# A change to a kernel

A Trainium2 kernel in Tile for eight cores. Each change is traced through the code before it is run; then its result is given, and at the end why.

## The inputs

From the reference program:

~~~python
D_MODEL = 1024
BATCH = 1
SEQ = 512
DEPTH = 1
CONV_DIM = 1024
CONV_WIDTH = 3
DIFF_HEADS = 8
DIFF_HEAD_DIM = 64
DIFF_V_DIM = 2 * DIFF_HEAD_DIM
Q_BLOCK = 128
N_BUCKETS = 32
MAX_DISTANCE = 128
MEM_LEN = 256
CROSS_HEADS = 4
CROSS_HEAD_DIM = D_MODEL // CROSS_HEADS
PEER_HEADS = 8
N_KEYS = 128
N_EXPERTS = N_KEYS * N_KEYS
PEER_TOPK = 16
PEER_DK = 256
PEER_DK_HALF = PEER_DK // 2
PEER_CHUNK = 128
IN_SPLITS = [CONV_DIM, CONV_DIM, CONV_DIM,
             DIFF_HEADS * 2 * DIFF_HEAD_DIM,
             DIFF_HEADS * 2 * DIFF_HEAD_DIM,
             DIFF_HEADS * DIFF_V_DIM,
             D_MODEL, D_MODEL]
IN_COLS = sum(IN_SPLITS)
kernel_name = "hybrid_conv_diffattn_peer_block"
~~~

The reference program's inputs, by name, type and shape, before any split over the cores:

~~~text
x: bfloat16 [1, 512, 1024]
mem: bfloat16 [1, 256, 1024]
norm_mix_g: bfloat16 [1, 1024]
w_in: bfloat16 [1, 1024, 8192]
conv_w: bfloat16 [1, 3, 1024]
w_conv_out: bfloat16 [1, 1024, 1024]
lambda_q1: bfloat16 [1, 64]
lambda_k1: bfloat16 [1, 64]
lambda_q2: bfloat16 [1, 64]
lambda_k2: bfloat16 [1, 64]
subln_g: bfloat16 [1, 128]
w_attn_out: bfloat16 [1, 1024, 1024]
w_mix_out: bfloat16 [1, 1024, 1024]
rel_bias: bfloat16 [32, 8]
norm_cross_g: bfloat16 [1, 1024]
norm_mem_g: bfloat16 [1, 1024]
w_cq: bfloat16 [1, 1024, 1024]
w_ckv: bfloat16 [1, 1024, 2048]
w_co: bfloat16 [1, 1024, 1024]
norm_ffn_g: bfloat16 [1, 1024]
w_pq: bfloat16 [1, 1024, 2048]
sub_keys: bfloat16 [1, 2, 8, 128, 128]
peer_u: bfloat16 [1, 16384, 1024]
peer_v: bfloat16 [1, 16384, 1024]
final_g: bfloat16 [1024]
~~~

## The kernel

This version passes the check below. Parts that the changes do not touch are left out, as marked.

~~~python
import math
import numpy as np
import concourse.bass as bass
from concourse import mybir
BF = mybir.dt.bfloat16
F16 = mybir.dt.float16
F32 = mybir.dt.float32
U16 = mybir.dt.uint16
I32 = mybir.dt.int32
AF = mybir.ActivationFunctionType
ALU = mybir.AluOpType
AX = mybir.AxisListType
ALL = ("core_a", "core_b", "hbm")
GROUPS = [list(range(8))]
def input_shard_spec():
    return {
        "peer_u": (None, ALL, None),
        "peer_v": (None, ALL, None),
        "rel_bias": (None, ALL),
    }
def _bucket_table():
    d = np.arange(-127, 256)
# ... lines 23 to 28 left out
    for m in range(383):
        if d[m] >= 0:
            oh[b[m], m] += 1.0
            oh[31, m] -= 1.0
        else:
            oh[32, m] = -1e30
    return oh
def kernel(tc, ins, outs):
# ... lines 37 to 41 left out
    def act(o, i, f, **k):
        return nc.scalar.activation(o, i, f, **k)
    def tt(o, a, b, op, e=None):
        return (e or nc.vector).tensor_tensor(o, a, b, op)
    def stt(o, a, s, b, op0, op1, **k):
        return nc.vector.scalar_tensor_tensor(o, a, s, b, op0, op1, **k)
    def ts(o, a, s1, s2, op0, op1=None, e=None, **k):
        if op1 is None:
            return (e or nc.vector).tensor_scalar(o, a, s1, None, op0, **k)
        return (e or nc.vector).tensor_scalar(o, a, s1, s2, op0, op1, **k)
    mm = nc.tensor.matmul
    ident_np = nc.inline_tensor(np.eye(128, dtype=np.float32), name="c_ident")
    oh_np = nc.inline_tensor(_bucket_table(), name="c_oh")
    iota_np = nc.inline_tensor(np.tile(np.repeat(np.arange(128, dtype=np.float16), 16), (128, 1)), name="c_iota")
    slots = []
    for a in range(16):
        nb = 16 if a == 0 else 8 if a == 1 else 5 if a < 4 else 3 if a < 8 else 1
        slots += [(a, b) for b in range(nb)]
    NS = len(slots)
    slotid_np = nc.inline_tensor(np.tile(np.arange(NS, dtype=np.float32), (128, 1)), name="c_slot")
    fscr = nc.dram_tensor("fscr", [1, 384], F32)
    with tc.sbuf_pool(name="P", bufs=1) as P, tc.sbuf_pool(name="W", bufs=8) as W, tc.psum_pool(
        name="ps", bufs=1
    ) as PS:
        def pmm(shape=(128, 512), dt=F32, n="mm"):
            return PS.tile(list(shape), dt, name="mm", tag="mm", bufs=5)
        def ptp(shape, dt):
            return PS.tile(list(shape), dt, name="tp", tag="tp", bufs=2)
        def psm(shape, dt=F32):
            return PS.tile(list(shape), dt, name="sm", tag="sm", bufs=1)
        def w16(shape, dt=BF, n="w16"):
            return W.tile(list(shape), dt, name=n, tag="w16")
        pa_cm = tc.sbuf_pool(name="A", bufs=1)
        A = pa_cm.__enter__()
        def t2(shape, dt, n):
            return A.tile(list(shape), dt, name=n, tag="t2", bufs=6)
        ms_cm = tc.manual_schedule()
        ms_cm.__enter__()
        def gated(ins, dep):
            if dep is not None:
                tc.add_manual_dep(
                    ins.ins,
                    dep.ins.name,
                    mybir.DependencyInfo(mybir.DependencyClass.Sync, mybir.DependencyReason.DATA),
                    reason="load order",
                )
        warm = A.tile([128, 256], BF, name="warm")
        nc.vector.memset(warm[:], 0.0)
        wps = pmm((128, 256))
        for _ in range(14):
            mm(wps[:], warm[:, 0:128], warm[:], start=True, stop=True)
        identf = P.tile([128, 128], F32, name="identf")
        nc.gpsimd.dma_start(out=identf[:], in_=ident_np[:, :])
        gv0 = A.tile([8, 128], BF, name="gv0")
        nc.gpsimd.dma_start(out=gv0[:], in_=ins["norm_mix_g"][0].rearrange("(k p) -> k p", p=128))
        rb = A.tile([33, 1], BF, name="rb")
        nc.vector.memset(rb[:], 1.0)
        nc.gpsimd.dma_start(out=rb[0:32, :], in_=ins["rel_bias"][:, :])
        ohm = A.tile([33, 383], F32, name="ohm")
        nc.gpsimd.dma_start(out=ohm[:], in_=oh_np[:, :])
        xn = [t2([128, 1024], BF, "xn") for _ in range(4)]
        for h in (slice(0, 512), slice(512, 1024)):
            for tb in range(4):
                e = nc.sync if tb < 2 else nc.scalar
                e.dma_start(out=xn[tb][:, h], in_=ins["x"][0, tb * 128 : tb * 128 + 128, h])
        nc.scalar.preload_act_table_set("natural_log_exp_and_others")
        vecs = A.tile([48, 128], BF, name="vecs")
        nc.vector.memset(vecs[:], 0.0)
        for r, n in ((1, "norm_cross_g"), (2, "norm_mem_g"), (3, "norm_ffn_g")):
            nc.gpsimd.dma_start(out=vecs[r * 8 : r * 8 + 8, :], in_=ins[n][0].rearrange("(k p) -> k p", p=128))
        nc.gpsimd.dma_start(out=vecs[32:40, :], in_=ins["final_g"].rearrange("(k p) -> k p", p=128))
        nc.gpsimd.dma_start(out=vecs[40:41, :], in_=ins["subln_g"][:, :])
        for r, n in enumerate(["lambda_q1", "lambda_k1", "lambda_q2", "lambda_k2"]):
            nc.gpsimd.dma_start(out=vecs[44 + r : 45 + r, 0:64], in_=ins[n][:, :])
        onesf = P.tile([128, 128], F32, name="onesf")
        nc.vector.memset(onesf[:], 1.0)
        onesh = P.tile([128, 128], F16, name="onesh")
        nc.vector.memset(onesh[:], 1.0)
        onesb = P.tile([128, 128], BF, name="onesb")
        nc.vector.memset(onesb[:], 1.0)
        epst = P.tile([128, 3], F32, name="epst")
# ... lines 123 to 125 left out
        identb = P.tile([128, 128], BF, name="identb")
        identh = P.tile([128, 128], F16, name="identh")
        nc.vector.tensor_copy(identb[:], identf[:])
        nc.vector.tensor_copy(identh[:], identf[:])
        rbf = A.tile([33, 1], F32, name="rbf")
        nc.vector.tensor_copy(rbf[:], rb[:])
        w_in = w16([128, 8, 8, 128], n="w_in")
        wiv = ins["w_in"][0].rearrange("(k p) (s c) -> p s k c", p=128, s=8)
        def load_in(*ss):
            for s in ss:
                nc.sync.dma_start(out=w_in[:, s], in_=wiv[:, s, :, bass.ds(col0, 128)])
        load_in(3, 4, 5, 1, 2)
        frow = A.tile([1, 383], F32, name="frow")
        hank = A.tile([128, 256], F32, name="hank")
        memw = w16([128, 8192], n="memw")
        xhl = w16([128, 2, 8, 512], F16, n="xhl")
        xhi, xlo = xhl[:, 0], xhl[:, 1]
        def bias_row():
            fps = psm([1, 383])
            mm(fps[:], rbf[:], ohm[:], start=True, stop=True)
            nc.vector.tensor_copy(frow[:], fps[:])
        def rstd_of(o, ss, n, eps):
            act(o, ss, AF.Ln, scale=1.0 / n, bias=epst[:, eps : eps + 1])
            act(o, o, AF.Exp, scale=-0.5)
        vt = P.tile([128, 48], F32, name="vt")
        gm1 = P.tile([128, 8], F32, name="gm1")
        tpv = ptp([128, 8], BF)
        nc.tensor.transpose(tpv[:], gv0[:], identb[0:8, 0:8])
        nc.vector.tensor_copy(gm1[:], tpv[:])
        def proj(s, p=None, lo=True, hi=True):
            p = p or pmm()
            for part, on in ((xhi, hi), (xlo, lo)):
                if on:
                    for k in range(8):
                        mm(
                            p[:],
                            w_in[:, s, k],
                            part[:, k],
                            start=(part is xhi and k == 0),
                            stop=(k == 7 and (part is xlo or not lo)),
                        )
            return p
        ssx = A.tile([128, 4], F32, name="ssx")
        rx = A.tile([128, 4], F32, name="rx")
        R = A.tile([128, 512], F32, name="R")
        R8 = A.tile([128, 512], F32, name="R8")
        R2 = A.tile([128, 512], F32, name="R2")
        def xsq(tb):
            jq = t2([128, 1024], BF, "jq")
            act(jq[:], xn[tb][:], AF.Square, accum_out=ssx[:, tb : tb + 1])
        pq_, pk_ = pmm(), pmm()
        tps_ = {}
        def x_t(k):
            tps_[k] = tp = (ptp, ptp, pmm, pmm)[k % 4]((128, 512), BF)
            for tb in range(4):
                nc.tensor.transpose(tp[:, tb * 128 : tb * 128 + 128], xn[tb][:, k * 128 : k * 128 + 128], identb[:])
        def x_hl(k):
            tp = tps_[k]
            act(xhi[:, k], tp[:], AF.Copy, scale=gm1[:, k : k + 1])
            stt(xlo[:, k], tp[:], gm1[:, k : k + 1], xhi[:, k], ALU.mult, ALU.subtract)
        def qk_hi(p, s_, k):
            mm(p[:], w_in[:, s_, k], xhi[:, k], start=(k == 0), stop=False)
        for k in range(4):
            x_t(k)
            x_hl(k)
        bias_row()
        for k in range(4, 8):
            x_t(k)
            x_hl(k)
            qk_hi(pq_, 3, 2 * k - 8)
            qk_hi(pq_, 3, 2 * k - 7)
        for k in range(8):
            qk_hi(pk_, 4, k)
        nc.sync.dma_start(out=fscr[:, 0:383], in_=frow[:])
        load_in(0)
        nc.sync.dma_start(out=hank[:], in_=bass.AP(fscr[:, :].tensor, 0, [[1, 128], [1, 256]]))
        load_in(6, 7)
        nc.sync.dma_start(out=vecs[41:44, :], in_=ins["conv_w"][0, :, bass.ds(col0, 128)])
        memh = memw[:].bitcast(F16)
        mn = memw[:, 0:2048].rearrange("p (k c) -> p k c", k=2)
        wkv = memw[:, 2048:4096].rearrange("p (s k c) -> p s k c", s=2, k=8)
        mT = memw[:, 4096:6144].rearrange("p (k m) -> p k m", k=8)
        wgf = memw[:, 4096:6144].bitcast(F32).rearrange("p (k c) -> p k c", k=8)
        wgk = memh[:, 6144:7168].rearrange("p (k c) -> p k c", k=8)
        wgv = memh[:, 7168:8192].rearrange("p (k c) -> p k c", k=8)
        wgl = memh[:, 2048:3072].rearrange("p (k c) -> p k c", k=8)
        nc.sync.dma_start(out=mn, in_=ins["mem"][0].rearrange("(k p) c -> p k c", p=128))
        wkvv = ins["w_ckv"][0].rearrange("(k p) (s c) -> p s k c", p=128, s=2)
        for s in range(2):
            nc.sync.dma_start(out=wkv[:, s], in_=wkvv[:, s, :, bass.ds(col0, 128)])
        xo = A.tile([64, 1024], BF, name="xo")
        nc.sync.dma_start(out=xo[:], in_=ins["x"][0, bass.ds(tok0, 64), :])
        keysn = P.tile([128, 2, 128], BF, name="keysn")
        def neww():
            return w16([128, 8, 1024])
        def loadw(t, name, ks=range(0, 8, 2), dep=None, c0=0):
            v = ins[name][0].rearrange("(k p) c -> p k c", p=128)
            for k in ks:
                gated(nc.sync.dma_start(out=t[:, k : k + 2], in_=v[:, k : k + 2, c0 : c0 + 1024]), dep)
        wconv, wattn, wmix, wcq = (neww() for _ in range(4))
        loadw(wconv, "w_conv_out")
        loadw(wattn, "w_attn_out")
        loadw(wmix, "w_mix_out")
        uview = ins["peer_u"][0].rearrange("(i p) d -> p i d", p=128)
        uns = []
        def uload(n, dep=None):
            for _ in range(n):
                un = P.tile([128, 1024], BF, name="un", bufs=4)
                gated(nc.sync.dma_start(out=un[:], in_=uview[:, len(uns), :]), dep)
                uns.append(un[:])
        kr = w16([128, 8192], F16)
        kva = kr[:, 0:6144].rearrange("p (r f) -> p r f", r=8)
        for tb in range(4):
            xsq(tb)
        rstd_of(rx[:], ssx[:], 1024, 0)
        proj(3, pq_, hi=False)
        proj(4, pk_, hi=False)
        rps = psm([128, 512])
        for tb in range(4):
            dgh = A.tile([128, 128], F16, name="dgh", bufs=4)
            dgl = A.tile([128, 128], F16, name="dgl", bufs=4)
            ts(dgh[:], identf[:], rx[:, tb : tb + 1], None, ALU.mult)
            stt(dgl[:], identf[:], rx[:, tb : tb + 1], dgh[:], ALU.mult, ALU.subtract)
            for part, first in ((dgh, True), (dgl, False)):
                mm(rps[:, tb * 128 : tb * 128 + 128], onesh[:], part[:], start=first, stop=not first)
        vv = A.tile([128, 4, 128], F16, name="vv")
        pv_ = pmm((128, 4, 128))
        for tb in range(4):
            for k in range(8):
                mm(pv_[:, tb], xhi[:, k, tb * 128 : tb * 128 + 128], w_in[:, 5, k], start=(k == 0), stop=(k == 7))
        act(R8[:], rps[:], AF.Copy, scale=0.125)
        act(R[:], rps[:], AF.Copy)
        act(R2[:], R[:], AF.Square)
        def hilo(p, r, n):
            f = t2([128, 512], F32, n)
            hi = A.tile([128, 512], F16, name=n + "h")
            lo = A.tile([128, 512], F16, name=n + "l")
            tt(f[:], p[:], r[:], ALU.mult)
            act(hi[:], f[:], AF.Copy)
            tt(lo[:], f[:], hi[:], ALU.subtract)
            return hi, lo
        qh, ql = hilo(pq_, R8, "q")
        kh, kl = hilo(pk_, R, "k")
        for tb in range(4):
            act(vv[:, tb], pv_[:, tb], AF.Copy, scale=rx[:, tb : tb + 1])
        tpv = ptp([128, 48], BF)
        nc.tensor.transpose(tpv[:], vecs[:], identb[0:48, 0:48])
        nc.vector.tensor_copy(vt[:], tpv[:])
        gmix, gcr, gmem, gffn, gfin = (vt[:, 8 * i : 8 * i + 8] for i in range(5))
        subg = P.tile([128, 1], F32, name="subg")
        ts(subg[:], vt[:, 40:41], 0.8, None, ALU.mult)
        lp = P.tile([128, 2], F32, name="lp")
        tt(lp[:, 0:1], vt[:, 44:45], vt[:, 45:46], ALU.mult)
        tt(lp[:, 1:2], vt[:, 46:47], vt[:, 47:48], ALU.mult)
        le = P.tile([128, 2], F32, name="le")
        nlam = P.tile([128, 1], F32, name="nlam")
        def lam():
            lps = psm([128, 2])
            mm(lps[:], onesf[:], lp[:], start=True, stop=True)
            act(le[:], lps[:], AF.Exp)
            tt(nlam[:], le[:, 1:2], le[:, 0:1], ALU.subtract)
            ts(nlam[:], nlam[:], -0.2, None, ALU.add)
        DD = A.tile([128, 256], F32, name="DD")
        nc.vector.tensor_copy(DD[:], hank[:, ::-1])
        snz = P.tile([128, 8, 2, 64], F16, name="snz")
        sng = P.tile([128, 8, 2, 64], F32, name="sng")
        oT = P.tile([128, 512], F16, name="oT")
        rz_ = P.tile([128, 8, 2, 64], F16, name="rz_")
        ro = P.tile([128, 8, 64], F16, name="ro")
        rg = P.tile([128, 8, 2, 64], F32, name="rg")
        def send(cc_, sem, dst, src, pat, kind="rearrange"):
            inc = cc_.remote_dma_broadcast_einops(dst, src, remote_sem=sem, **{kind: pat})
            cc_.wait_inc(sem, inc, acquire=[dst])
        marks = P.tile([1, 8], F32, name="marks")
        nmark = [0]
        def mark():
            nmark[0] += 1
            return nc.gpsimd.memset(marks[:, nmark[0] - 1 : nmark[0]], 0.0)
        ab = {}
        def att_s(i):
            w = (i + 1) * 128
            S = [pmm((128, 512)) for _ in range(2)]
            qs = slice(i * 128, i * 128 + 128)
            nm = A.tile([128, 2], F32, name="nm", bufs=2)
            d = min(w, 256)
            for n, (a, b) in enumerate(((qh, kh), (qh, kl), (ql, kh))):
                for c in range(2):
                    cs = slice(c * 64, c * 64 + 64)
                    mm(S[c][:, 0:w], a[cs, qs], b[cs, 0:w], start=(n == 0), stop=(n == 2))
            ab[i] = S, nm, w, d
        def att_e(i):
            S, nm, w, d = ab[i]
            for c in range(2):
                tt(S[c][:, w - d : w], S[c][:, w - d : w], DD[:, 256 - d :], ALU.add)
            for c in range(2):
                nc.vector.tensor_reduce(nm[:, c : c + 1], S[c][:, 0:w], AX.X, ALU.max, negate=True)
            pe = A.tile([128, 2, 512], F16, name="pe", bufs=2)
            z = A.tile([128, 2], F32, name="z", bufs=2)
            for c in range(2):
                act(pe[:, c, 0:w], S[c][:, 0:w], AF.Exp, bias=nm[:, c : c + 1], accum_out=z[:, c : c + 1])
            ab[i] = pe, z, w
        def att_a(i):
            pe, z, w = ab[i]
            rz = A.tile([128, 3], F32, name="rz", bufs=2)
            nc.vector.reciprocal(rz[:, 0:2], z[:])
            stt(rz[:, 2:3], z[:, 0:1], rz[:, 1:2], nlam[:], ALU.mult, ALU.mult)
            at = A.tile([128, 512], F16, name="at", bufs=2)
            stt(at[:, 0:w], pe[:, 1, 0:w], rz[:, 2:3], pe[:, 0, 0:w], ALU.mult, ALU.add)
            ab[i] = (at, rz)
        def att_p(i):
            at, rz = ab[i]
            tp = ptp([128, 4, 128], F16)
            for j in range(i + 1):
                nc.tensor.transpose(tp[:, j], at[:, j * 128 : j * 128 + 128], identh[:])
            aT = A.tile([128, 4, 128], F16, name="aT", bufs=2)
            act(aT[:, 0 : i + 1], tp[:, 0 : i + 1], AF.Copy)
            ab[i] = (aT, rz)
        def att_v(i):
            aT, rz = ab[i]
            po = psm([128, 128])
            for j in range(i + 1):
                mm(po[:], aT[:, j], vv[:, j], start=(j == 0), stop=(j == i))
            sso = A.tile([128, 1], F32, name="sso", bufs=2)
            jk = A.tile([128, 128], F32, name="jk", bufs=2)
            act(jk[:], po[:], AF.Square, scale=rz[:, 0:1], accum_out=sso[:])
            rstd_of(sso[:], sso[:], 128, 1)
            ab[i] = po, sso, rz
        def att_n(i):
            po, sso, rz = ab[i]
            on = A.tile([128, 128], F16, name="on", bufs=2)
            ts(on[:], po[:], sso[:], rz[:, 0:1], ALU.mult, ALU.mult)
            ab[i] = on
        def att_t(i):
            tp = ptp([128, 128], F16)
            nc.tensor.transpose(tp[:], ab[i][:], identh[:])
            return act(oT[:, i * 128 : i * 128 + 128], tp[:], AF.Copy, scale=subg[:])
        def bl(t):
            return t[:, 0:512].rearrange("p (s t) -> p s t", s=8)
        ssm = A.tile([128, 2], F32, name="ssm")
        rm = A.tile([128, 2], F32, name="rm")
        kvs = P.tile([128, 3, 256], F16, name="kvs")
        Rm = A.tile([128, 256], F32, name="Rm")
        def mem_sq(tb):
            act(t2([128, 1024], BF, "jq")[:], mn[:, tb], AF.Square, accum_out=ssm[:, tb : tb + 1])
        dgm = []
        def mem_rstd():
            rstd_of(rm[:], ssm[:], 1024, 0)
        def mem_dg():
            for tb in range(2):
                dg = A.tile([128, 128], F32, name="dg", bufs=2)
                ts(dg[:], identf[:], rm[:, tb : tb + 1], None, ALU.mult)
                dgm.append(dg)
        def mem_stats():
            rps = psm([128, 256])
            for tb in range(2):
                mm(rps[:, tb * 128 : tb * 128 + 128], onesf[:], dgm[tb][:], start=True, stop=True)
            act(Rm[:], rps[:], AF.Copy)
        def mem_w():
            gb = gmem.unsqueeze(2).to_broadcast([128, 8, 128])
            tt(wgf, wkv[:, 0], gb, ALU.mult, nc.gpsimd)
            nc.gpsimd.tensor_copy(wgk, wgf)
            tt(wgl, wgf, wgk, ALU.subtract, nc.gpsimd)
            tt(wgv, wkv[:, 1], gb, ALU.mult, nc.gpsimd)
        def mem_t(k, e=None):
            tp = ptp([128, 2, 256], BF)
            for j in range(2):
                for tb in range(2):
                    nc.tensor.transpose(
                        tp[:, j, tb * 128 : tb * 128 + 128], mn[:, tb, (k + j) * 128 : (k + j) * 128 + 128], identb[:]
                    )
            if e == "act":
                act(mT[:, k : k + 2], tp[:], AF.Copy)
            else:
                nc.vector.tensor_copy(mT[:, k : k + 2], tp[:])
        def mem_k():
            p = pmm((128, 256))
            for k in range(8):
                mm(p[:], wgk[:, k], mT[:, k], start=(k == 0), stop=False)
                mm(p[:], wgl[:, k], mT[:, k], start=False, stop=(k == 7))
            kf = A.tile([128, 256], F32, name="kf")
            tt(kf[:], p[:], Rm[:], ALU.mult)
            act(kvs[:, 0], kf[:], AF.Copy)
            tt(kvs[:, 1], kf[:], kvs[:, 0], ALU.subtract)
        def mem_v():
            p = pmm((128, 2, 128))
            for mt in range(2):
                ms = slice(mt * 128, mt * 128 + 128)
                for k in range(8):
                    mm(p[:, mt], mT[:, k, ms], wgv[:, k], start=(k == 0), stop=(k == 7))
            for mt in range(2):
                act(kvs[:, 2, mt * 128 : mt * 128 + 128], p[:, mt], AF.Copy, scale=rm[:, mt : mt + 1])
        def half(p, s_, part, ks=range(8), last=False):
            for k in ks:
                mm(p[:], w_in[:, s_, k], part[:, k], start=(part is xhi and k == 0), stop=(last and k == 7))
        gts = [t2([128, 512], F32, "gt") for _ in range(2)]
        def gate(g, p):
            tt(gts[g][:], p[:], R[:], ALU.mult)
            ts(gts[g][:], gts[g][:], -80.0, None, ALU.max)
        def gate2(g):
            act(gts[g][:], gts[g][:], AF.Exp, scale=-1.0)
        def gate3(g):
            act(gts[g][:], gts[g][:], AF.Ln, bias=onesf[:, 0:1])
            act(sng[:, :, g, :], bl(gts[g]), AF.Exp, scale=-1.0)
        p = pmm()
        half(p, 1, xhi)
        half(p, 1, xlo, range(0, 4))
        att_s(0)
        lam()
        mem_w()
        half(p, 1, xlo, range(4, 8), True)
        att_e(0)
        mem_sq(0)
        att_a(0)
        cc = t2([128, 512], F32, "cc")
        tt(cc[:], p[:], R2[:], ALU.mult)
        p = pmm()
        half(p, 2, xhi)
        att_s(1)
        att_e(1)
        half(p, 2, xlo, last=True)
        att_p(0)
        mem_sq(1)
        u = A.tile([128, 514], F32, name="u")
        nc.gpsimd.memset(u[:, 0:2], 0.0)
        tt(u[:, 2:514], p[:], cc[:], ALU.mult)
        cv = t2([128, 512], F32, "cv")
        act(cv[:], u[:, 2:514], AF.Copy, scale=vt[:, 43:44])
        att_s(2)
        att_v(0)
        att_a(1)
        att_e(2)
        p = pmm()
        half(p, 0, xhi)
        att_p(1)
        stt(cv[:], u[:, 1:513], vt[:, 42:43], cv[:], ALU.mult, ALU.add)
        stt(cv[:], u[:, 0:512], vt[:, 41:42], cv[:], ALU.mult, ALU.add)
        att_n(0)
        att_s(3)
        half(p, 0, xlo, last=True)
        att_v(1)
        att_a(2)
        att_e(3)
        att_t(0)
        mem_rstd()
        tt(cv[:], cv[:], R[:], ALU.mult)
        zz = t2([128, 512], F32, "zz")
        tt(zz[:], p[:], cv[:], ALU.mult)
        att_p(2)
        act(snz[:, :, 0, :], bl(zz), AF.Copy)
        att_n(1)
        att_a(3)
        mem_dg()
        g1 = tt(snz[:, :, 1, :], bl(zz), snz[:, :, 0, :], ALU.subtract)
        cx = tc.collective(replica_groups=GROUPS, shared_outs=[rz_[:], ro[:], rg[:], kva], sems=4)
        cc_ = cx.__enter__()
        sz, so, sg_, sk = cc_.sems
        send(cc_, sz, rz_[:].rearrange("p r i t -> p r (i t)"), snz[:].rearrange("p r i t -> p r (i t)"), "R p S f -> S p R f")
        loadw(wcq, "w_cq", (0, 2), mark())
        p6, p7 = pmm(), pmm()
        half(p6, 6, xhi, last=True)
        half(p7, 7, xhi, range(0, 4))
        att_v(2)
        att_t(1)
        half(p7, 7, xhi, range(4, 6))
        att_p(3)
        att_n(2)
        mem_t(0)
        att_v(3)
        gate(0, p6)
        half(p7, 7, xhi, range(6, 8), last=True)
        att_t(2)
        att_n(3)
        mem_t(2)
        gate2(0)
        att_t(3)
        send(cc_, so, ro[:], oT[:].rearrange("p (s t) -> p s t", s=8), "R p S f -> S p R f")
        loadw(wcq, "w_cq", (4, 6), mark())
        gate(1, p7)
        mem_t(4)
        mem_t(6)
        gate2(1)
        H0, H1 = range(0, 4), range(4, 8)
        def seg(ps, w, part, ks, first, last, cts=range(8)):
            pair = isinstance(ps, list)
            for ct in cts:
                o = ps[ct // 4][:, ct % 4] if pair else ps[:, ct]
                for j, k in enumerate(ks):
                    mm(
                        o,
                        w[:, k, ct * 128 : ct * 128 + 128],
                        part[:, k],
                        start=(first and j == 0 and ct % (4 if pair else 8) == 0),
                        stop=(last and j == len(ks) - 1 and ct % (4 if pair else 8) == (3 if pair else 7)),
                    )
        def ppair():
            return [pmm((128, 4, 64)) for _ in range(2)]
        py = pmm((128, 8, 64))
        seg(py, wconv, rz_[:, :, 0], H0, True, False)
        gate3(0)
        gate3(1)
        send(cc_, sg_, rg[:].rearrange("p r i t -> p r (i t)"), sng[:].rearrange("p r i t -> p r (i t)"), "R p S f -> S p R f")
        uload(4, mark())
        mem_stats()
        seg(py, wconv, rz_[:, :, 0], H1, False, False)
        seg(py, wconv, rz_[:, :, 1], H0, False, False)
        mem_k()
        mem_v()
        send(cc_, sk, kva, kvs[:].rearrange("p i m -> p (i m)"), "R p f -> S p R f", "repeat")
        g1 = mark()
        cx.__exit__(None, None, None)
        tp = ptp([128, 8, 64], BF)
        for k in range(8):
            nc.tensor.transpose(tp[:, k], xo[:, k * 128 : k * 128 + 128], identb[0:64, 0:64])
        xoT = P.tile([128, 8, 64], BF, name="xoT")
        act(xoT[:], tp[:], AF.Copy)
        seg(py, wconv, rz_[:, :, 1], H1, False, True)
        pa_cm.__exit__(None, None, None)
        C_cm = tc.sbuf_pool(name="C", bufs=1, reuse_waits="tile")
        C = C_cm.__enter__()
        def c2(n, dt=F32, shape=(128, 8, 64)):
            return C.tile(list(shape), dt, name=n, tag="c2", bufs=4)
        def c1(n, dt=F16, shape=(128, 8, 64)):
            return C.tile(list(shape), dt, name=n, tag="c1", bufs=7)
        wco, una = neww(), neww()
        wpq = C.tile([128, 8, 256], BF, name="wpq")
# ... lines 551 to 562 left out
        hfa = C.tile([128, 8, 8, 64], F16, name="hfa")
        hx = tc.collective(replica_groups=GROUPS, shared_outs=[hfa[:]], sems=1)
        hc_ = hx.__enter__()
        UT = [w16([128, 8, 8, 128]), w16([128, 8, 8, 128])]
        udone = [0]
        def utr(n, e=None, alloc=None, more=False, later=None):
            for _ in range(n):
                i = udone[0]
                if i == 16:
                    return
                udone[0] += 1
                tp = (alloc or (pmm if more and i % 5 > 1 else ptp))((128, 8, 128), BF)
                for k in range(8):
                    nc.tensor.transpose(tp[:, k], uns[i][:, k * 128 : k * 128 + 128], identb[:])
                if later is not None:
                    later.append((UT[i // 8][:, i % 8], tp))
                elif e == "act" or (e is None and i % 2):
                    act(UT[i // 8][:, i % 8], tp[:], AF.Copy)
                else:
                    nc.vector.tensor_copy(UT[i // 8][:, i % 8], tp[:])
        def lin2(ps, w, hi, lo, first=True, mid=None):
            if lo is not None:
                seg(ps, w, hi, H0, first, False)
                seg(ps, w, hi, H1, False, False)
                if mid:
                    mid()
                hi, first = lo, False
            seg(ps, w, hi, range(8), first, True, H0)
            seg(ps, w, hi, range(8), first, True, H1)
        def b8(v, n=8):
            return v.unsqueeze(1).to_broadcast([128, n, 64])
        def b64(v):
            return v.unsqueeze(2).to_broadcast([128, v.shape[1], 64])
        def halves():
            return (slice(0, 4), slice(4, 8))
        def split(f, n, outh=None):
            hi = c1(n + "h")
            lo = c1(n + "l")
            return hi, lo
        def sqsum(px):
            sq = c1("sq", BF)
            for h in halves():
                act(sq[:, h], px[h.start // 4][:], AF.Square)
            def mid():
                ss = psm([128, 64])
                for k in range(8):
                    mm(ss[:], onesb[:], sq[:, k], start=(k == 0), stop=(k == 7))
                mid.ss = ss
            return mid
# ... lines 612 to 622 left out
        for h in halves():
            tt(m1[:, h], m1[:, h], m2[:, h], ALU.add)
            tt(mgl[:, h], m1[:, h], mgh[:, h], ALU.subtract)
        px1 = ppair()
        for h in halves():
            mm(px1[h.start // 4][:], identb[:], xoT[:, h], start=True, stop=False)
        lin2(px1, wmix, mgh, mgl, first=False)
        hcf = c2("hcf")
        hch = c1("hch")
# ... lines 632 to 634 left out
        for h in halves():
            tt(hcf[:, h], px1[h.start // 4][:], b64(gcr[:, h]), ALU.mult)
            tt(hcl[:, h], hcf[:, h], hch[:, h], ALU.subtract)
        mid = sqsum(px1)
        utr(1, "act")
        x1h = c1("x1h")
        x1l = c1("x1l")
        for h in halves():
            act(x1h[:, h], px1[h.start // 4][:], AF.Copy)
        for h in halves():
            tt(x1l[:, h], px1[h.start // 4][:], x1h[:, h], ALU.subtract)
        rc = C.tile([128, 64], F32, name="rc")
        def mid_c():
            mid()
            act(rc[:], mid.ss[:], AF.Ln, scale=1.0 / 1024, bias=epst[:, 0:1])
            act(rc[:], rc[:], AF.Exp, scale=-0.5, bias=epst[:, 2:3])
        pcq = ppair()
        lin2(pcq, wcq, hch, hcl, mid=mid_c)
# ... lines 653 to 657 left out
        for h in halves():
            tt(cqf[:, h], pcq[h.start // 4][:], b8(rc[:], 4), ALU.mult)
            tt(cql[:, h], cqf[:, h], cqh[:, h], ALU.subtract)
        utr(1, "act")
        Sx = [pmm((128, 256)), pmm((128, 256))]
        ex = c2("ex", F32, (128, 2, 256))
        pxn = c1("pxn", F16, (128, 2, 256))
# ... lines 665 to 679 left out
        nmx = C.tile([128, 2], F32, name="nmx")
        zx = C.tile([128, 2], F32, name="zx")
        for hl in range(2):
            nc.vector.tensor_reduce(nmx[:, hl : hl + 1], Sx[hl][:], AX.X, ALU.max, negate=True)
            act(ex[:, hl], Sx[hl][:], AF.Exp, bias=nmx[:, hl : hl + 1], accum_out=zx[:, hl : hl + 1])
        for hl in range(2):
            nc.vector.reciprocal(zx[:, hl : hl + 1], zx[:, hl : hl + 1])
            ts(pxn[:, hl], ex[:, hl], zx[:, hl : hl + 1], None, ALU.mult)
        coT = c1("coT")
        pT = c1("pT", F16, (128, 2, 2, 128))
        def xpt(hl):
            tp = ptp([128, 2, 128], F16)
            for mt in range(2):
                nc.tensor.transpose(tp[:, mt], pxn[:, hl, mt * 128 : mt * 128 + 128], identh[:])
            act(pT[:, hl], tp[:], AF.Copy)
        pcos = []
        def xpv(hl):
            if not pcos:
                pcos.append(pmm((128, 8, 64)))
            pco = pcos[0]
            for hp in range(2):
                for dt in range(2):
                    kt = 4 * hl + 2 * hp + dt
                    for mt in range(2):
                        mm(
# ... lines 705 to 711 left out
        keysT = C.tile([128, 2, 128], BF, name="keysT")
        for h in halves():
            mm(px2[h.start // 4][:], identh[:], x1h[:, h], start=True, stop=False)
            mm(px2[h.start // 4][:], identh[:], x1l[:, h], start=False, stop=False)
        late = []
        utr(1, alloc=psm, later=late)
        utr(1, alloc=pmm, later=late)
        xpt(0)
        xpt(1)
        act(late[0][0], late[0][1][:], AF.Copy)
        nc.vector.tensor_copy(late[1][0], late[1][1][:])
        xpv(0)
        utr(1, "act")
        xpv(1)
        uload(4)
        seg(px2, wco, coT, H0, False, False)
        seg(px2, wco, coT, H1, False, True)
        xg = c2("xg")
        mid = sqsum(px2)
        for h in halves():
            tt(xg[:, h], px2[h.start // 4][:], b64(gffn[:, h]), ALU.mult)
        tp = ptp([128, 2, 128], BF)
        for c in range(2):
            nc.tensor.transpose(tp[:, c], keysn[:, c], identb[:])
        nc.vector.tensor_copy(keysT[:], tp[:])
        x2s = P.tile([128, 8, 64], F32, name="x2s")
        hfh = c1("hfh")
        rf = C.tile([128, 64], F32, name="rf")
# ... lines 740 to 749 left out
        for h in halves():
            act(x2s[:, h], px2[h.start // 4][:], AF.Copy)
        utr(16, more=True)
        actt = w16([128, 16, 512])
        qf = C.tile([128, 4, 2, 128], F16, name="qf")
        sc = C.tile([128, 8, 128], F32, name="sc")
        def query(q):
            p = pmm((128, 2, 128))
            for c in range(2):
                for k in range(8):
                    mm(
                        p[:, c],
                        wpq[:, k, c * 128 : c * 128 + 128],
                        hfa[:, :, k, q * 16 : q * 16 + 16],
                        start=(k == 0),
                        stop=(k == 7),
                    )
            return act(qf[:, q], p[:], AF.Copy)
        def scores(q):
            p = psm((128, 2, 128))
            for c in range(2):
                mm(p[:, c], qf[:, q, c], keysT[:, c], start=True, stop=True)
            act(sc[:, 2 * q : 2 * q + 2], p[:], AF.Copy)
        v16 = C.tile([128, 8, 16], F32, name="v16")
        i16 = C.tile([128, 8, 16], U16, name="i16")
        def top_keys(g0):
            gs = (g0, g0 + 1)
            s2 = [C.tile([128, 128], F32, name="s2", bufs=4) for _ in gs]
            for g in gs:
                nc.vector.max(v16[:, g, 0:8], sc[:, g])
            for n, g in enumerate(gs):
                nc.vector.match_replace(s2[n][:], v16[:, g, 0:8], sc[:, g], -3.0e38)
            for n, g in enumerate(gs):
                nc.vector.max(v16[:, g, 8:16], s2[n][:])
            for n, g in enumerate(gs):
                nc.vector.max_index(i16[:, g, 0:8], v16[:, g, 0:8], sc[:, g])
                nc.vector.max_index(i16[:, g, 8:16], v16[:, g, 8:16], s2[n][:])
        last_act = [None]
        def umm(lo, hi):
            for i in range(lo, hi):
                p = pmm((128, 4, 8, 16))
                for k in range(8):
                    mm(
                        p[:],
                        UT[i // 8][:, i % 8, k],
                        hfa[:, :, k, :].rearrange("p r (q t) -> p q r t", q=4),
                        start=(k == 0),
                        stop=(k == 7),
                    )
                last_act[0] = act(actt[:, i], p[:].rearrange("p q r t -> p (q r t)"), AF.Gelu)
        v4 = v16[:].rearrange("p (h c) k -> p h c k", c=2)
        i4 = C.tile([128, 4, 2, 16], F32, name="i4")
        cand = C.tile([128, 4, NS], F32, name="cand")
        ce = C.tile([128, 4, NS], F32, name="ce")
        tsv = C.tile([128, 4, 16], F32, name="tsv")
        tci = C.tile([128, 4, 16], U16, name="tci")
        sg = C.tile([128, 4, 16], F32, name="sg")
        ebase = C.tile([128, 16], F32, name="ebase")
        nc.vector.memset(ebase[:], math.e)
        tcf = C.tile([128, 4, 16], F32, name="tcf")
        sel = C.tile([128, 4, 16], F32, name="sel")
        zs = C.tile([128, 4], F32, name="zs")
        selh = C.tile([128, 4, 16, 3], F16, name="selh")
        seli = C.tile([128, 4, 3, 16], I32, name="seli")
        selr = C.tile([64, 8, 48], F16, name="selr")
        selT = C.tile([128, 3, 64], F16, name="selT")
        def top_pairs(pr, mid=None):
            qs = slice(pr * 2, pr * 2 + 2)
            nc.vector.tensor_copy(i4[:, qs], i16[:].rearrange("p (h c) k -> p h c k", c=2)[:, qs])
            ts(i4[:, qs, 0], i4[:, qs, 0], 128.0, None, ALU.mult)
            off = 0
            for a0, na, nb in ((0, 1, 16), (1, 1, 8), (2, 2, 5), (4, 4, 3), (8, 8, 1)):
                def sl(t):
                    return t[:, qs, off : off + na * nb].rearrange("p h (a b) -> p h a b", b=nb)
                def av(t):
                    return t[:, qs, 0, a0 : a0 + na].unsqueeze(3).to_broadcast([128, 2, na, nb])
                def bv(t):
                    return t[:, qs, 1, 0:nb].unsqueeze(2).to_broadcast([128, 2, na, nb])
# ... lines 828 to 831 left out
            s3 = {h: C.tile([128, NS], F32, name="s3", bufs=2) for h in hs}
# ... lines 833 to 838 left out
            for h in hs:
                nc.vector.max_index(tci[:, h, 0:8], tsv[:, h, 0:8], cand[:, h])
                nc.vector.max_index(tci[:, h, 8:16], tsv[:, h, 8:16], s3[h][:])
            tt(sg[:, qs], tsv[:, qs], tsv[:, qs, 0:1].to_broadcast([128, 2, 16]), ALU.subtract)
            tt(sg[:, qs], ebase[:].unsqueeze(1).to_broadcast([128, 2, 16]), sg[:, qs], ALU.pow, nc.gpsimd)
            nc.vector.tensor_copy(tcf[:, qs], tci[:, qs])
            for h in hs:
                if mid and h == hs[1]:
                    mid()
                for k in range(16):
                    jk2 = C.tile([128, NS], F32, name="jk2", bufs=6)
# ... lines 850 to 868 left out
        def sel_send(pr):
            send(
                gc_,
                gc_.sems[4 + pr],
                selr[pr * 32 : pr * 32 + 32],
                selh[:, 2 * pr : 2 * pr + 2].rearrange("p q k j -> p q (k j)"),
                "R (S t) q f -> S (q t) R f",
            )
        def sel_t(pr):
            ps_ = slice(pr * 32, pr * 32 + 32)
            tps = ptp([128, 3, 32], F16)
            sv = selr[:].rearrange("p r (k j) -> p (r k) j", j=3)
            for j in range(3):
                nc.tensor.transpose(tps[:, j], sv[ps_, :, j], identh[ps_, ps_])
            act(selT[:, :, ps_], tps[:], AF.Copy)
# ... lines 884 to 887 left out
        def onehots(q):
            o = ohb[:, q % 2]
            qs = slice(q * 16, q * 16 + 16)
            for j in range(2):
                tt(o[:, j], iota[:], selT[:, j, qs].unsqueeze(1).to_broadcast([128, 128, 16]), ALU.is_equal)
            tt(o[:, 0], o[:, 0], selT[:, 2, qs].unsqueeze(1).to_broadcast([128, 128, 16]), ALU.mult)
        def gmm(q):
            o = ohb[:, q % 2]
            for t0, n, al in ((0, 4, ptp), (4, 4, ptp), (8, 4, pmm), (12, 4, pmm)):
                pg = al((128, n, 128), F32)
                for r in range(n):
                    t = t0 + r
                    mm(pg[:, r], o[:, 1, :, t], o[:, 0, :, t], start=True, stop=True)
                act(
                    Gown[:, q].rearrange("p c i t -> p (c i) t")[:, :, t0 : t0 + n],
                    pg[:].rearrange("p q e -> p e q"),
                    AF.Copy,
                )
        def wmul(q, i0=0, i1=16):
            a3 = actt[:, i0:i1, q * 128 : q * 128 + 128].rearrange("p i (r t) -> p i r t", r=8)
            tt(a3, a3, Grecv[:, q, :, i0:i1].rearrange("p r i t -> p i r t"), ALU.mult)
        def vmm(q, half, mid=None):
            for d0 in range(half * 4, half * 4 + 4, 2):
                p = pmm((128, 2, 128))
# ... lines 912 to 925 left out
        def gsend(q, cc_=None, sem=None):
            send(
                cc_ or gc_,
                sem or gc_.sems[q],
                Grecv[:, q].rearrange("p r i t -> p r (i t)"),
                Gown[:, q].rearrange("p c i t -> p c (i t)"),
                "R p S f -> S p R f",
            )
        gq = query(0)
        slot = C.tile([128, NS], F32, name="slot")
        nc.sync.dma_start(out=slot[:], in_=slotid_np[:, :])
        iota = C.tile([128, 128, 16], F16, name="iota")
# ... lines 938 to 940 left out
        for half in range(2):
# ... lines 942 to 984 left out
        def ysend(q):
            send(yc, yc.sems[q], yw[:, 1, q], yw[:, 0, q], "R p S f -> S p R f")
# ... lines 987 to 990 left out
        def fin_a(q):
            qs = slice(q * 16, q * 16 + 16)
            py = psm([128, 8, 16])
            mm(py[:], identf[:], x2s[:, :, qs], start=True, stop=False)
            for r in range(8):
                mm(py[:], identb[:], yw[:, 1, q, r], start=False, stop=(r == 7))
            sq = C.tile([128, 8, 16], BF, name="sqf", bufs=2)
            act(sq[:], py[:], AF.Square)
            xf = C.tile([128, 8, 16], F16, name="xf", bufs=2)
            tt(xf[:], py[:], gfin.unsqueeze(2).to_broadcast([128, 8, 16]), ALU.mult)
            fs[q] = sq, xf
        xall = c2("xall", F32, (128, 8, 48))
        def fin_r(q):
            qs = slice(q * 16, q * 16 + 16)
            yr = c2("yr", F32, (128, 128))
            nc.vector.tensor_reduce(yr[:], yw[:, 1, q].rearrange("p r f -> p f r"), AX.X, ALU.add)
            tt(xall[:, :, qs], yr[:].rearrange("p (k t) -> p k t", k=8), x2s[:, :, qs], ALU.add)
        def fin_x(q, n):
            qs = slice(q * 16, q * 16 + n)
            sq = c1("sq0", BF, (128, 8, n))
            act(sq[:], xall[:, :, qs], AF.Square)
            xf = c1("xf0", F16, (128, 8, n))
            tt(xf[:], xall[:, :, qs], gfin.unsqueeze(2).to_broadcast([128, 8, n]), ALU.mult)
            fs[q] = sq, xf
        def fin_b(q, n=16):
# ... lines 1016 to 1020 left out
            r = C.tile([n, 1], F32, name="rfin%d" % q)
# ... lines 1022 to 1029 left out
        def fin_o(dst, q, n, dep=None):
            gated(nc.sync.dma_start(out=dst, in_=fa[q * 32 : q * 32 + n]), dep)
# ... lines 1032 to 1058 left out
~~~

## The check

Each version is built for the chip and then run in the instruction-level simulator with its race detector on. The run must end, and the outputs must be finite and agree with the reference within bounds. A version can fail by a data race, a semaphore race, a deadlock, NaN or inf, wrong values, a read of memory that it has not written, or a refusal by the build. The simulator fills memory that was never written with NaN and refuses most reads of bytes that still belong to an earlier tile. Tile gives a tile its slot at its first write; tiles of one tag take their slots in the order in which the code first writes them, while other ready work may be reordered; a deadlock over slots is found when the kernel is built.

## Change 1, to the kernel above

~~~diff
--- before.py
+++ after.py
@@ -3,6 +3,7 @@
 import concourse.bass as bass
 from concourse import mybir
 BF = mybir.dt.bfloat16
+F32R = mybir.dt.float32r
 F16 = mybir.dt.float16
 F32 = mybir.dt.float32
 U16 = mybir.dt.uint16
@@ -138,8 +139,14 @@
         frow = A.tile([1, 383], F32, name="frow")
         hank = A.tile([128, 256], F32, name="hank")
         memw = w16([128, 8192], n="memw")
-        xhl = w16([128, 2, 8, 512], F16, n="xhl")
-        xhi, xlo = xhl[:, 0], xhl[:, 1]
+        xr = w16([128, 8, 512], F32R, n="xr")
+        w32 = w16([128, 4, 8, 128], F32R, n="w32")
+        wslot = {3: 0, 4: 1, 5: 2, 1: 3, 2: 0, 0: 1, 6: 2, 7: 3}
+        def wcast(s_, e):
+            if e is nc.scalar:
+                act(w32[:, wslot[s_]], w_in[:, s_], AF.Copy)
+            else:
+                e.tensor_copy(w32[:, wslot[s_]], w_in[:, s_])
         def bias_row():
             fps = psm([1, 383])
             mm(fps[:], rbf[:], ohm[:], start=True, stop=True)
@@ -152,19 +159,6 @@
         tpv = ptp([128, 8], BF)
         nc.tensor.transpose(tpv[:], gv0[:], identb[0:8, 0:8])
         nc.vector.tensor_copy(gm1[:], tpv[:])
-        def proj(s, p=None, lo=True, hi=True):
-            p = p or pmm()
-            for part, on in ((xhi, hi), (xlo, lo)):
-                if on:
-                    for k in range(8):
-                        mm(
-                            p[:],
-                            w_in[:, s, k],
-                            part[:, k],
-                            start=(part is xhi and k == 0),
-                            stop=(k == 7 and (part is xlo or not lo)),
-                        )
-            return p
         ssx = A.tile([128, 4], F32, name="ssx")
         rx = A.tile([128, 4], F32, name="rx")
         R = A.tile([128, 512], F32, name="R")
@@ -181,21 +175,28 @@
                 nc.tensor.transpose(tp[:, tb * 128 : tb * 128 + 128], xn[tb][:, k * 128 : k * 128 + 128], identb[:])
         def x_hl(k):
             tp = tps_[k]
-            act(xhi[:, k], tp[:], AF.Copy, scale=gm1[:, k : k + 1])
-            stt(xlo[:, k], tp[:], gm1[:, k : k + 1], xhi[:, k], ALU.mult, ALU.subtract)
-        def qk_hi(p, s_, k):
-            mm(p[:], w_in[:, s_, k], xhi[:, k], start=(k == 0), stop=False)
+            if k % 2:
+                ts(xr[:, k], tp[:], gm1[:, k : k + 1], None, ALU.mult)
+            else:
+                act(xr[:, k], tp[:], AF.Copy, scale=gm1[:, k : k + 1])
+        def half(p, s_, ks=range(8)):
+            for k in ks:
+                mm(p[:], w32[:, wslot[s_], k], xr[:, k], start=(k == 0), stop=(k == 7))
         for k in range(4):
             x_t(k)
             x_hl(k)
         bias_row()
+        wcast(3, nc.vector)
+        wcast(5, nc.gpsimd)
         for k in range(4, 8):
             x_t(k)
             x_hl(k)
-            qk_hi(pq_, 3, 2 * k - 8)
-            qk_hi(pq_, 3, 2 * k - 7)
-        for k in range(8):
-            qk_hi(pk_, 4, k)
+            half(pq_, 3, range(2 * k - 8, 2 * k - 6))
+        wcast(4, nc.vector)
+        half(pk_, 4)
+        wcast(1, nc.gpsimd)
+        wcast(2, nc.gpsimd)
+        wcast(0, nc.gpsimd)
         nc.sync.dma_start(out=fscr[:, 0:383], in_=frow[:])
         load_in(0)
         nc.sync.dma_start(out=hank[:], in_=bass.AP(fscr[:, :].tensor, 0, [[1, 128], [1, 256]]))
@@ -233,13 +234,13 @@
                 un = P.tile([128, 1024], BF, name="un", bufs=4)
                 gated(nc.sync.dma_start(out=un[:], in_=uview[:, len(uns), :]), dep)
                 uns.append(un[:])
-        kr = w16([128, 8192], F16)
+        kr = w16([128, 8192], F16, n="kr")
         kva = kr[:, 0:6144].rearrange("p (r f) -> p r f", r=8)
         for tb in range(4):
             xsq(tb)
         rstd_of(rx[:], ssx[:], 1024, 0)
-        proj(3, pq_, hi=False)
-        proj(4, pk_, hi=False)
+        pv_ = pmm()
+        half(pv_, 5)
         rps = psm([128, 512])
         for tb in range(4):
             dgh = A.tile([128, 128], F16, name="dgh", bufs=4)
@@ -249,10 +250,6 @@
             for part, first in ((dgh, True), (dgl, False)):
                 mm(rps[:, tb * 128 : tb * 128 + 128], onesh[:], part[:], start=first, stop=not first)
         vv = A.tile([128, 4, 128], F16, name="vv")
-        pv_ = pmm((128, 4, 128))
-        for tb in range(4):
-            for k in range(8):
-                mm(pv_[:, tb], xhi[:, k, tb * 128 : tb * 128 + 128], w_in[:, 5, k], start=(k == 0), stop=(k == 7))
         act(R8[:], rps[:], AF.Copy, scale=0.125)
         act(R[:], rps[:], AF.Copy)
         act(R2[:], R[:], AF.Square)
@@ -266,8 +263,13 @@
             return hi, lo
         qh, ql = hilo(pq_, R8, "q")
         kh, kl = hilo(pk_, R, "k")
-        for tb in range(4):
-            act(vv[:, tb], pv_[:, tb], AF.Copy, scale=rx[:, tb : tb + 1])
+        vT = t2([128, 512], F16, "vT")
+        tt(vT[:], pv_[:], R[:], ALU.mult)
+        def v_t():
+            tp = ptp([128, 4, 128], F16)
+            for tb in range(4):
+                nc.tensor.transpose(tp[:, tb], vT[:, tb * 128 : tb * 128 + 128], identh[:])
+            act(vv[:], tp[:], AF.Copy)
         tpv = ptp([128, 48], BF)
         nc.tensor.transpose(tpv[:], vecs[:], identb[0:48, 0:48])
         nc.vector.tensor_copy(vt[:], tpv[:])
@@ -414,9 +416,6 @@
                     mm(p[:, mt], mT[:, k, ms], wgv[:, k], start=(k == 0), stop=(k == 7))
             for mt in range(2):
                 act(kvs[:, 2, mt * 128 : mt * 128 + 128], p[:, mt], AF.Copy, scale=rm[:, mt : mt + 1])
-        def half(p, s_, part, ks=range(8), last=False):
-            for k in ks:
-                mm(p[:], w_in[:, s_, k], part[:, k], start=(part is xhi and k == 0), stop=(last and k == 7))
         gts = [t2([128, 512], F32, "gt") for _ in range(2)]
         def gate(g, p):
             tt(gts[g][:], p[:], R[:], ALU.mult)
@@ -427,72 +426,71 @@
             act(gts[g][:], gts[g][:], AF.Ln, bias=onesf[:, 0:1])
             act(sng[:, :, g, :], bl(gts[g]), AF.Exp, scale=-1.0)
         p = pmm()
-        half(p, 1, xhi)
-        half(p, 1, xlo, range(0, 4))
+        half(p, 1)
         att_s(0)
         lam()
+        wcast(6, nc.scalar)
         mem_w()
-        half(p, 1, xlo, range(4, 8), True)
         att_e(0)
-        mem_sq(0)
+        v_t()
         att_a(0)
         cc = t2([128, 512], F32, "cc")
         tt(cc[:], p[:], R2[:], ALU.mult)
         p = pmm()
-        half(p, 2, xhi)
+        half(p, 2)
         att_s(1)
         att_e(1)
-        half(p, 2, xlo, last=True)
         att_p(0)
-        mem_sq(1)
         u = A.tile([128, 514], F32, name="u")
         nc.gpsimd.memset(u[:, 0:2], 0.0)
         tt(u[:, 2:514], p[:], cc[:], ALU.mult)
         cv = t2([128, 512], F32, "cv")
         act(cv[:], u[:, 2:514], AF.Copy, scale=vt[:, 43:44])
+        p = pmm()
+        half(p, 0)
         att_s(2)
         att_v(0)
         att_a(1)
         att_e(2)
-        p = pmm()
-        half(p, 0, xhi)
         att_p(1)
         stt(cv[:], u[:, 1:513], vt[:, 42:43], cv[:], ALU.mult, ALU.add)
         stt(cv[:], u[:, 0:512], vt[:, 41:42], cv[:], ALU.mult, ALU.add)
-        att_n(0)
-        att_s(3)
-        half(p, 0, xlo, last=True)
-        att_v(1)
-        att_a(2)
-        att_e(3)
-        att_t(0)
-        mem_rstd()
         tt(cv[:], cv[:], R[:], ALU.mult)
         zz = t2([128, 512], F32, "zz")
         tt(zz[:], p[:], cv[:], ALU.mult)
-        att_p(2)
         act(snz[:, :, 0, :], bl(zz), AF.Copy)
-        att_n(1)
-        att_a(3)
-        mem_dg()
+        wcast(7, nc.scalar)
+        att_n(0)
+        att_s(3)
         g1 = tt(snz[:, :, 1, :], bl(zz), snz[:, :, 0, :], ALU.subtract)
         cx = tc.collective(replica_groups=GROUPS, shared_outs=[rz_[:], ro[:], rg[:], kva], sems=4)
         cc_ = cx.__enter__()
         sz, so, sg_, sk = cc_.sems
         send(cc_, sz, rz_[:].rearrange("p r i t -> p r (i t)"), snz[:].rearrange("p r i t -> p r (i t)"), "R p S f -> S p R f")
         loadw(wcq, "w_cq", (0, 2), mark())
+        att_v(1)
+        att_a(2)
+        att_e(3)
+        att_t(0)
+        att_p(2)
+        mem_sq(0)
+        mem_sq(1)
+        mem_rstd()
+        att_n(1)
+        att_a(3)
+        mem_dg()
         p6, p7 = pmm(), pmm()
-        half(p6, 6, xhi, last=True)
-        half(p7, 7, xhi, range(0, 4))
+        half(p6, 6)
+        half(p7, 7, range(0, 4))
         att_v(2)
         att_t(1)
-        half(p7, 7, xhi, range(4, 6))
+        half(p7, 7, range(4, 6))
         att_p(3)
         att_n(2)
         mem_t(0)
         att_v(3)
         gate(0, p6)
-        half(p7, 7, xhi, range(6, 8), last=True)
+        half(p7, 7, range(6, 8))
         att_t(2)
         att_n(3)
         mem_t(2)
~~~

### Trace

1. The diff, in order.
 - `F32R` names float32r.
 - `xhl` goes. `xr` [128,8,512] and `w32` [128,4,8,128], both F32R, enter tag `w16`. `wslot` and `wcast` are new and copy a `w_in` section into a `w32` section.
 - `proj` is removed.
 - `x_hl` writes `xr[:, k]`, on the Vector engine for odd k and the Scalar engine for even k. `half` is redefined with one pass.
 - The q/k loop uses `half`. `wcast` of sections 3, 5, 4, 1, 2, 0 is placed among these lines.
 - `kr` gets a name.
 - `pv_` is now `half(pv_, 5)`, ahead of `rps`. The old V block goes.
 - `vT` and `v_t` write `vv` by PE transposes.
 - The old `half` goes.
 - The attention, convolution and gate sequence is reordered, with `wcast(6)` and `wcast(7)` on the Scalar engine. `mem_sq`, `mem_rstd` and `mem_dg` now come after the first send.

2. Sizes in tag `w16`. `xr` is 8·512·4 = 16384 bytes per partition, and `w32` is 4·8·128·4 = 16384. The existing maximum is 8192 bf16 elements, also 16384. The slot size and the pool total do not change.

3. Slot count in `w16`, bufs=8. The first-written order is now w_in, memw, xr, w32, wconv, wattn, wmix, then wcq and kr in some order: nine tiles against eight slots. Does the ninth find a slot? The last printed reader of `w_in` is `wcast(7, nc.scalar)`, since `half` reads only `w32`. It stands ahead of `cx = tc.collective(...)` and of both wcq loads. Whichever of wcq and kr comes ninth can take w_in's slot, with no need for anything later in the code. At `wco, una = neww(), neww()` the tiles finished with are xr, w32, memw and wconv, four as before (w_in, xhl, memw, wconv). No cycle appears.

4. Reuse of `w32` sections under `wslot`.
 - Section 0 holds s=3, then s=2. `wcast(2)` follows the last `half(pq_, 3, ...)`, trip k=7 with range(6, 8).
 - Section 1 holds s=4, then s=0. `wcast(0)` follows `half(pk_, 4)`.
 - Section 2 holds s=5, then s=6. `half(pv_, 5)` precedes `wcast(6)`.
 - Section 3 holds s=1, then s=7. `half(p, 1)` precedes `wcast(7)`.
 Every overwrite is traced after the reads of the old value, and Tile adds the waits. The destination side is sound.

5. The source side: is each `w_in[:, s]` written before its cast?
 - The early line is `load_in(3, 4, 5, 1, 2)`. It covers casts 3, 5, 4, 1 and 2.
 - `load_in(6, 7)` comes after the `hank` load and ahead of `wcast(6)` and `wcast(7)`. These are covered.
 - Section 0 is different. The new lines read `wcast(1, nc.gpsimd)`, `wcast(2, nc.gpsimd)`, `wcast(0, nc.gpsimd)`, then the context lines `nc.sync.dma_start(out=fscr[:, 0:383], in_=frow[:])` and `load_in(0)`. The cast of section 0 is traced one DMA ahead of the load that fills it.

6. Does anything else fill `w_in[:, 0]` first? The tile is created by `w_in = w16([128, 8, 8, 128], n="w_in")`, and the only printed writer is the DMA in `load_in`, per section: `out=w_in[:, s]`. Section 0 is bytes 0 to 2047 of the tile's row (8·128·2 = 2048 each), and none of the sections 3, 4, 5, 1, 2 touches it. There is no memset. `w_in` is also the first tile of its tag, so no earlier tile held that slot.

7. Could Tile run the load first anyway? Dependencies follow traced order. The cast reads section 0, then `load_in(0)` writes it, which is a write after a read: the DMA is made to wait for the cast. So the cast is ordered ahead of the load on every schedule. It is not a race, because the two accesses are ordered, but in the wrong direction. Nor does it hang: the cast waits only for `half(pk_, 4)` and gpsimd work already supplied.

8. What follows: GpSimd `tensor_copy` reads 1024 elements per partition that were never written, which the simulator has as NaN, into `w32[:, 1]`. If the run were allowed on, `half(p, 0)` would multiply them, `zz` would be NaN, and the convolution send would spread it. The origin is the unwritten read.

9. Remaining places: operand rules. Both matmul operands of `half` are F32R. The output is [128,512] fp32 = 2048 bytes, one bank. GpSimd casts touch only SBUF, as the Trainium skill's PSUM page requires. The Trainium skill does not say how a builder checks float32r producers; every producer here writes an F32R tile directly.

10. Accumulation. `half(pq_, 3, range(0, 2))` starts at k=0, and `range(6, 8)` stops at k=7. It reads `xr[:, 0]` to `xr[:, 7]`, all written by then: at k=7, `x_hl(7)` precedes it. `half(p7, 7, ...)` splits 0–3, 4–5 and 6–7 with one start.

11. V path. `w32` section 2 as stationary gives V transposed, [dim, token], scaled per token by `R`. `vT` is F16, and four 128-column transposes return [token, dim] to `vv`. `v_t()` precedes the first `att_v(0)`. Shapes agree.

12. PSUM tag `mm`, bufs=5: pq_, pk_, pv_ and then p need four slots, and the first three end at `hilo` and `vT`. `att_s(0)` adds two, which find pq_'s and pk_'s slots. With `half(p, 0)` ahead of `att_s(2)`, the section-2 p was already read by `tt(u[:, 2:514], ...)`. No cycle.

13. Moved memory steps: `mem_sq(0)`, `mem_sq(1)`, `mem_rstd` and `mem_dg` keep their order ahead of `mem_stats` and `mem_v`. `mn` is disjoint from the `memw` ranges written by `mem_w` and `mem_t`. This closes.

14. Weighing. One fault is certain on every schedule: `wcast(0, nc.gpsimd)` reads `w_in[:, 0]` before `load_in(0)`, its only printed writer. It is met early, ahead of attention and any send. NaN downstream is its consequence, so E is the nearest rival label. The forecast is a failure by reading memory that was never written.

Verdict before the run: it reads memory that it has not written, or goes out of bounds (chance of passing: 4 in 100).

### Result

The version read memory that it had not written, or went out of bounds.

~~~text
concourse.bass_interp.WorkerFailure: Worker process crashed during simulation: 1 (exit code 1), 2 (exit code 1), 3 (exit code 1), 4 (exit code 1), 5 (exit code 1), 6 (exit code 1), 7 (exit code 1), 8 (exit code 1)
Worker 1 raised RuntimeError: Attempt to read data for sbuf tensor w_in_176 (id: 23) accessed memory that's uninitialized
(The other workers' errors are in this exception's `raised`, and on stderr.)
~~~

## Trying a fix

Step 5 found this: the message's `w_in_176` is the tile `w_in`, whose section 0 `wcast(0, nc.gpsimd)` reads before `load_in(0)` fills it. A repair must trace that load ahead of the cast; the other seven sections are already loaded first.

~~~diff
--- before.py
+++ after.py
@@ -197,7 +197,7 @@
         wcast(1, nc.gpsimd)
         wcast(2, nc.gpsimd)
-        wcast(0, nc.gpsimd)
         nc.sync.dma_start(out=fscr[:, 0:383], in_=frow[:])
         load_in(0)
+        wcast(0, nc.gpsimd)
         nc.sync.dma_start(out=hank[:], in_=bass.AP(fscr[:, :].tensor, 0, [[1, 128], [1, 256]]))
         load_in(6, 7)
~~~

The cast now reads section 0 after its load and still precedes `half(p, 0)`; it replaces section 4 in `w32` after `half(pk_, 4)`. The load depends only on earlier work, so no cycle is added, and no tile or byte is added. What remains is what the early stop hid: float32r precision and the reordered attention. The counts by hand close. Chance of passing: 85 in 100.

The patched version passed the check.

The run confirms the patch within this check and shows no fault in what the early stop had hidden; the patched version was not run on a chip. The patch cures the fault: the load now precedes the cast, and all of the change is kept. The only new wait is the one the data needs, of the cast on its load. The cast could also stand later, anywhere ahead of `half(p, 0)`.

## Why change 1 failed

The deciding rule is that Tile takes dependencies from the order in which the code writes the accesses; it comes from the code's order and the message. Before the change, `half(p, 0, xhi)` was the first reader of section 0 and stood long after `load_in(0)`. A chip would be harmed too (not run): the cast would copy whatever SBUF held into `w32[:, 1]`, and `half(p, 0)` would feed it to the convolution.

The trace in hindsight. The forecast was right. Steps 5 to 7 decided it and hold: the source-side check found the fault, and the tracked order makes it a wrong order and not a race. Recounted: 16384 bytes for `xr` and for `w32`, nine `w16` tiles against eight slots before `wco`, 2048 bytes per `w_in` section, 1024 elements read. Step 3 is false in a detail: it lists `memw` ahead of `xr` and `w32`, which is the order of the tile calls, while `memw` is first written by the `mn` load, after `x_hl(0)` and `wcast(3, nc.vector)`; its count of nine tiles and its conclusion stand. Step 12 is inexact: it leaves out the earlier `mm` tiles of `wps` and of `x_t` for k = 2, 3, 6 and 7, and by its own count of four tiles against five slots `att_s(0)` needs only one of the slots that `pq_`, `pk_` and `pv_` give back, not two; its conclusion stands. The patched version differs from the failing one only in the cast's place, so its pass settles for this check the doubt in step 9 about F32R producers, and the slot and bank questions of steps 3, 4 and 12.

To carry over. When a change adds a copy from a tile that is loaded piece by piece, match each copied section to the load that fills it and check that the load is written earlier in the code, because Tile orders a later load behind the read.
